# A change to a kernel

A Trainium2 kernel in Tile. Each change is traced through the code before it is run; then its result is given, and at the end why.

## The inputs

From the reference program:

~~~python
D_MODEL = 1024
BATCH = 1
SEQ = 1024
DEPTH = 2
N_MIXERS = 2
N_LRU_LAYERS = (DEPTH + N_MIXERS - 1) // N_MIXERS
N_RWKV_LAYERS = DEPTH // N_MIXERS
D_RNN = 1280
LRU_BLOCKS = 10
LRU_BLOCK = D_RNN // LRU_BLOCKS
CONV_WIDTH = 4
LRU_C = 8.0
LRU_MIN_RAD = 0.9
LRU_MAX_RAD = 0.999
RW_HEAD = 64
RW_HEADS = D_MODEL // RW_HEAD
LORA_DECAY = 64
LORA_AAA = 64
LORA_MV = 32
LORA_GATE = 160
N_SHIFT_MIX = 6
RW_GN_EPS = 64e-5
D_FF = ((8 * D_MODEL // 3 + 255) // 256) * 256
D_PLE = 256
RMS_EPS = 1e-6
_first_inputs = first_inputs
_narrow_inputs = first_inputs
DEPTH_2 = 1
D_MIX = D_MODEL
D_SSM = D_MIX // 2
D_ATTN = D_MIX // 2
SSM_GROUP_CH = 16
SSM_GROUPS = D_SSM // SSM_GROUP_CH
SSM_STATE = 64
HEAD_DIM = 64
N_HEADS = D_ATTN // HEAD_DIM
KV_HEADS = 2
Q_PER_KV = N_HEADS // KV_HEADS
WINDOW = 128
BLOCK = 128
EPS = 1e-6
SPLIT_SIZES = (D_SSM, D_SSM, N_HEADS * HEAD_DIM, KV_HEADS * HEAD_DIM, KV_HEADS * HEAD_DIM, D_ATTN)
D_IN = sum(SPLIT_SIZES)
def setup_inputs(seed=0):
    out = dict(first_inputs(seed))
    for name, value in second_inputs(seed + 1).items():
        if name != "x":
            out[name + "_2"] = value
    return out
def setup_inputs(seed=0):
    import zlib
    import numpy as np
    out = dict(_drawn_inputs(seed))
    spreads = {}
    factors = {'ssm_b_glu_2': 8.0, 'attn_sinks_2': 3.68, 'pl_b_gate_2': 8.0}
    for name, (base, spread) in spreads.items():
        noise = np.random.default_rng([zlib.crc32(name.encode()), seed]).standard_normal(out[name].shape)
        drawn = base * np.exp(spread * noise) if base else spread * noise
        out[name] = jnp.asarray(drawn.astype(out[name].dtype))
    for name, factor in factors.items():
        out[name] = (out[name] * factor).astype(out[name].dtype)
    return out
~~~

## The kernel

This version passes the check below. Parts that the changes do not touch are left out, as marked.

~~~python
from collections import deque
from contextlib import ExitStack
from itertools import chain, islice
import concourse.bass as bass
import concourse.tile as tile
from concourse import mybir
from concourse.masks import make_identity
F32 = mybir.dt.float32
F32R = mybir.dt.float32r
I32 = mybir.dt.int32
AF = mybir.ActivationFunctionType
ALU = mybir.AluOpType
ADD, SUB, MUL, MAX = ALU.add, ALU.subtract, ALU.mult, ALU.max
# ... lines 14 to 16 left out
HALF = 512
# ... lines 18 to 22 left out
class Weights:
    def __init__(self, nc, ctx, tc, bufs=3, raw=2):
        self.nc = nc
        self.raw = ctx.enter_context(tc.tile_pool(name="wraw", bufs=raw))
        self.split = ctx.enter_context(tc.tile_pool(name="wsplit", bufs=bufs))
        self.nraw = raw
# ... lines 29 to 34 left out
    def _load(self, i):
        key, parts, kp, nk, m = self.jobs[i]
        t = self.raw.tile([128, 1024], F32, tag="wr", name="wr")
# ... lines 38 to 42 left out
    def _split(self, i):
        key, parts, kp, nk, m = self.jobs[i]
        t = self.loaded[i]
        hi = self.split.tile([128, 1024], F32R, tag="whi", name="whi")
        lo = self.split.tile([128, 1024], F32R, tag="wlo", name="wlo")
        s = (slice(0, kp), slice(0, nk * m))
        self.nc.scalar.copy(out=hi[s], in_=t[s])
        if kp < 128:
            s = (slice(64, 96), s[1])
            self.nc.vector.tensor_tensor(out=hi[s], in0=t[s], in1=f32(hi[s]), op=SUB)
        else:
            self.nc.vector.tensor_tensor(out=lo[s], in0=t[s], in1=f32(hi[s]), op=SUB)
# ... lines 55 to 79 left out
class Kernel:
# ... lines 81 to 122 left out
    def load_vecs(self, pool):
# ... lines 124 to 134 left out
        total = sum(n for _, n in chunks)
        self.vecs = self.const.tile([128, total], F32, name="vecs")
        base = 0
        for z, (cur, n) in enumerate(chunks):
# ... lines 139 to 150 left out
    def t512(self, tag, bufs=2, dt=F32, n=HALF, pool=None):
# ... lines 152 to 167 left out
    def split(self, hi, lo, src):
        self.nc.scalar.copy(out=hi, in_=src)
        self.nc.vector.tensor_tensor(out=lo, in0=src, in1=f32(hi), op=SUB)
    def split3(self, out, src, q):
        self.nc.scalar.copy(out=out[0:96, :], in_=src[0:96, :])
        r = slice(32 * q, 32 * q + 32)
        self.nc.vector.tensor_tensor(out=out[r, :], in0=src[r, :], in1=f32(out[r, :]), op=SUB)
# ... lines 175 to 179 left out
    def norm_add(self, s, k, half, h=None):
        self.norm_split(s, k, half, h)
        self.norm_sq(s, k, half)
    def norm_split(self, s, k, half, h=None):
# ... lines 184 to 186 left out
        hi = s["pool"][half].tile([128, HALF], F32R, tag=f"hi{k}_{half}", name="hgh")
        lo = s["pool"][half].tile([128, HALF], F32R, tag=f"lo{k}_{half}", name="hgl")
        nc.scalar.activation(out=hi, in_=h, func=AF.Copy, scale=g)
        nc.vector.scalar_tensor_tensor(out=lo, in0=h, scalar=g, in1=f32(hi), op0=MUL, op1=SUB)
# ... lines 191 to 194 left out
        if half not in s["acc"]:
# ... lines 196 to 203 left out
    def norm_rstd(self, s, half):
# ... lines 205 to 208 left out
        nc.scalar.activation(out=r, in_=p, func=AF.Sqrt, scale=1.0 / D, bias=self.epsc)
# ... lines 210 to 224 left out
    def load_x(self, yp):
# ... lines 226 to 229 left out
        for half in range(2):
            for c in range(2):
                for t in range(4):
                    if t < 3:
                        a = yp.tile([128, HALF], F32, tag=f"y{'hl'[c]}{t}_{half}", name="xt")
# ... lines 235 to 239 left out
            if half == 0:
                self.W.prefetch()
                next(vecs)
        for half in range(2):
            for k in range(KD):
# ... lines 245 to 251 left out
                if half == 0 and k == 0:
                    next(vecs)
# ... lines 254 to 256 left out
        yield from vecs
# ... lines 258 to 272 left out
    def hawk_consts(self, pool):
        nc = self.nc
        tt = nc.vector.tensor_tensor
        v10 = lambda n, o=0: self.vecs[:, self.vcol[n] + o:self.vcol[n] + o + 10]
        self.cb = pool.tile([128, 10], F32, name="convb")
        tt(out=self.cb, in0=v10("lru_conv_w"), in1=v10("lru_conv_w", 10), op=ADD)
        for q in (20, 30):
            tt(out=self.cb, in0=self.cb, in1=v10("lru_conv_w", q), op=ADD)
        tt(out=self.cb, in0=self.cb, in1=v10("lru_b_in", 10), op=MUL)
        tt(out=self.cb, in0=self.cb, in1=v10("lru_conv_b"), op=ADD)
# ... lines 283 to 286 left out
        nc.scalar.activation(out=t[0], in_=t[0], func=AF.Exp, scale=-1.0)
# ... lines 288 to 300 left out
    def hawk(self, yp):
        def ht(tag, bufs=2, dt=F32, n=HALF):
# ... lines 303 to 305 left out
        tt, act = nc.vector.tensor_tensor, nc.scalar.activation
# ... lines 307 to 311 left out
        def rec_product(j, half, w):
# ... lines 313 to 317 left out
            R = ht("hR", 2, n=HALF + 3)
            if half == 0:
                nc.vector.tensor_scalar(out=R[:, 0:3], in0=self.ones[:, 0:3], scalar1=self.v("lru_b_in", 10 + j),
                                        scalar2=-1.0, op0=MUL, op1=MUL)
            else:
                nc.vector.tensor_copy(out=R[:, 0:3], in_=st[j, 0]["R"][:, HALF:HALF + 3])
            tt(out=R[:, 3:], in0=p, in1=n0["rstd"][half], op=MUL)
            st[j, half] = {"R": R}
        def rec_conv(j, half):
            R = st[j, half]["R"]
            X = ht("hX", 2)
            cw = self.vcol["lru_conv_w"]
            nc.vector.tensor_scalar(out=X, in0=R[:, 0:HALF], scalar1=self.vecs[:, cw + j:cw + j + 1],
                                    scalar2=self.cb[:, j:j + 1], op0=MUL, op1=ADD)
            for q in range(1, 4):
                c = cw + 10 * q + j
                nc.vector.scalar_tensor_tensor(out=X, in0=R[:, q:q + HALF], scalar=self.vecs[:, c:c + 1],
                                               in1=X, op0=MUL, op1=ADD)
            xh, xl = ht("hxh", 2, F32R), ht("hxl", 2, F32R)
            self.split(xh, xl, X)
            st[j, half].update(X=X, xs=(xh, xl))
# ... lines 339 to 346 left out
        def bd_weights(j):
            t = ht("wb", 1, n=256)
            for q, n in enumerate(("lru_w_gate_a", "lru_w_gate_x")):
# ... lines 350 to 353 left out
        def bd_gates(j, w):
            for half in range(2):
# ... lines 356 to 363 left out
                nc.gpsimd.tensor_tensor(out=s["i"], in0=s["i"], in1=s["X"], op=MUL)
            for half in range(2):
                s = st[j, half]
                act(out=s["b"], in_=s["r"], func=AF.Tanh, scale=self.hc[:, j:j + 1])
        def bd_decay(j):
            for half in range(2):
                s = st[j, half]
                act(out=s["a"], in_=s["r"], func=AF.Exp, scale=self.hc[:, j:j + 1])
                act(out=s["r"], in_=s["a"], func=AF.Square)
                nc.vector.scalar_tensor_tensor(out=s["b"], in0=s["r"], scalar=1.0, in1=s["b"], op0=ADD, op1=MUL)
            for half in range(2):
                b = st[j, half]["b"]
                act(out=b, in_=b, func=AF.Sqrt, scale=-1.0)
# ... lines 377 to 387 left out
        def bd_split(j, half):
            if j < 9:
                yh, yl = (yp.tile([128, HALF], F32R, tag=f"y{q}{j % 3}_{half}", name="y") for q in "hl")
# ... lines 391 to 411 left out
        def out_last(a):
            wq = [self.W.get(("hout", a, q)) for q in range(2)]
            for half in range(2):
                for m in range(8):
                    w = tuple(t[:, :, (m % 4) * 128:(m % 4 + 1) * 128] for t in wq[m // 4])
                    out_rows(a, m, half, w)
                    self.norm_add(self.n1, m, half)
                    yield
                self.norm_done(self.n1, half)
        x = self.load_x(yp)
        for _ in range(8):
            next(x)
        for j in range(11):
            if j < 10:
                w = self.W.get(("hrec", j))
            if j == 0:
                rec(0, 0, w)
                wg = self.W.get(("hgate", 0))
                yield from x
# ... lines 431 to 455 left out
            if j < 10:
                for a, q in self.HO.get(j, ()):
                    yield from outp(a, q)
            else:
                self.n1 = self.norm_begin(self.hg, lambda k: self.v("norm_ffn", k))
                yield from outp(6, 0)
                yield from outp(6, 1)
# ... lines 463 to 465 left out
        yield from out_last(8)
# ... lines 467 to 480 left out
    def ffn(self, i, nin, nout, mp, blocks):
        nc = self.nc
        tt = nc.vector.tensor_tensor
        for (a, e), halves in blocks:
            mid = {}
            for f in range(a, e):
                g = {}
                for u in range(2):
                    w = self.W.get(("fin", i, f, u, halves))
                    for half in halves:
                        p = self.psum()
                        self.mm3(p, w, self.xof(nin, half), 8)
                        self.run_deferred()
                        t = self.t512(f"f{u}_{half}", 1, pool=mp)
                        tt(out=t, in0=p, in1=nin["rstd"][half], op=MUL)
                        if u == 0:
                            nc.scalar.activation(out=t, in_=t, func=AF.Silu)
                            g[half] = t
                        else:
                            tt(out=t, in0=t, in1=g[half], op=MUL)
                            hi = mp.tile([128, HALF], F32R, tag=f"mh{f - a}_{half}", name="mh")
                            lo = mp.tile([128, HALF], F32R, tag=f"ml{f - a}_{half}", name="ml")
                            self.split(hi, lo, t)
                            mid[f - a, half] = (hi, lo)
                        yield
            last = e == 22
            for m in range(8):
                w = self.W.get(("fout", i, a, m, halves))
                for half in halves:
                    p = self.psum()
                    self.mm3(p, w, lambda k: mid[k, half], e - a)
                    self.run_deferred()
                    self.add_h(m, half, p)
                    if last:
                        self.norm_add(nout, m, half)
                        if m == 7:
                            self.norm_done(nout, half)
                    yield
    def load_p(self, r, src, pool, halves=(0, 1)):
        nc = self.nc
        for half in halves:
# ... lines 522 to 524 left out
            for k in range(2):
# ... lines 526 to 528 left out
                hi = pool.tile([128, HALF], F32R, tag=f"ph{k}_{half}", name="ph")
                lo = pool.tile([128, HALF], F32R, tag=f"pl{k}_{half}", name="pl")
                nc.scalar.copy(out=hi, in_=p)
                nc.vector.tensor_tensor(out=lo, in0=p, in1=f32(hi), op=SUB)
# ... lines 533 to 540 left out
    def ple(self, i, nin, pp, fin, halves, last=None, px=None):
        nc = self.nc
        tt = nc.vector.tensor_tensor
        ld = None
        if px is None:
            px = {}
            ld = self.load_p(px, self.i["p"][i, 0], pp, halves)
            next(ld)
        for m in range(8):
# ... lines 550 to 563 left out
            if m == 0 and ld is not None:
                for _ in ld:
# ... lines 566 to 577 left out
    RC = 0.6065306597126334
# ... lines 579 to 594 left out
    def rw_consts(self, pool):
# ... lines 596 to 618 left out
        self.dec = pool.tile([128, 2, 8, 8], F32, name="dec")
# ... lines 620 to 632 left out
        wk, wr, wv = r(i["rw_w_rkv"][0, 1]), r(i["rw_w_rkv"][0, 0]), r(i["rw_w_rkv"][0, 2])
# ... lines 634 to 646 left out
    def rw_shift(self, half, ap):
# ... lines 648 to 653 left out
        for k in range(8):
# ... lines 655 to 664 left out
            nc.gpsimd.tensor_tensor(out=d, in0=x[:, 0:HALF], in1=x[:, 1:], op=SUB)
# ... lines 666 to 680 left out
    def rw_proj(self, half, ap):
# ... lines 682 to 684 left out
        def at(tag, bufs=2, dt=F32, n=HALF):
# ... lines 686 to 690 left out
        for j in range(8):
# ... lines 692 to 694 left out
            nc.scalar.copy(out=t, in_=p)
            act(out=sq, in_=t, func=AF.Square, scale=self.v("rw_k_k", j))
# ... lines 697 to 705 left out
        def lora(name, c, r, f):
# ... lines 707 to 710 left out
            if f is None:
                nc.scalar.copy(out=lo[r, :], in_=p[0:64, :])
# ... lines 713 to 717 left out
        for j in range(8):
# ... lines 719 to 721 left out
            nc.scalar.copy(out=t, in_=p)
# ... lines 723 to 728 left out
        for f in range(4):
            w = [self.W.get(("rv", half, f, 0)), self.W.get(("rv", half, f, 1))]
            for q in range(4):
# ... lines 732 to 740 left out
                nc.scalar.copy(out=vt, in_=p[:, 0:256])
                nc.sync.dma_start(out=self.vD[half * 4 + q, :, f * 256:(f + 1) * 256], in_=vt)
                yield
        x = mix(5)
        for q, m in ((0, 128), (1, 32)):
            w = self.W.get(("rg1", half, q))
            p = self.psum()
            self.mm3(p[0:m, :], w, lambda k: x[k], 8, m=m)
            t = at("kt")
            act(out=t[0:m, :], in_=p[0:m, :], func=AF.Sigmoid)
            nc.sync.dma_start(out=self.sgD[q * 128:q * 128 + m, hs], in_=t[0:m, :])
            yield
    def rw_elem(self, half, ap):
        nc = self.nc
        tt, ts, stt, act = (nc.vector.tensor_tensor, nc.vector.tensor_scalar,
                            nc.vector.scalar_tensor_tensor, nc.scalar.activation)
        gtt = nc.gpsimd.tensor_tensor
        hs = slice(half * HALF, (half + 1) * HALF)
        def at(tag, bufs=2, dt=F32, n=HALF):
            return self.t512(tag, bufs, dt, n, ap)
# ... lines 761 to 767 stand in the diff
                nc.sync.dma_start(out=x[e][r, :], in_=self.loD[halves[e], hs])
            for r in halves:
                nc.sync.dma_start(out=raw[e][r, :], in_=self.i[n][0])
        for e in range(2):
            nc.scalar.copy(out=X[e], in_=x[e])
            nc.scalar.copy(out=W2[e], in_=raw[e])
            r = halves[1 - e]
            tt(out=X[e][r, :], in0=x[e][r, :], in1=f32(X[e][r, :]), op=SUB)
            r = halves[e]
            tt(out=wl[r, :], in0=raw[e][r, :], in1=f32(W2[e][r, :]), op=SUB)
        yield
        lane = None
        v4 = lambda t: t.rearrange("p (a b c) -> p a b c", b=2, c=64)
        v3 = lambda t: t.rearrange("p (a b) -> p a b", b=128)
        def products(j, AR, KB, rk):
            pb = self.psum("g")
            for q in range(4):
                nc.tensor.matmul(pb[:, 2 * q:2 * q + 2], rk[:, q * 128:(q + 1) * 128], self.hsel[:, 0, 0:2],
                                 start=True, stop=True)
# ... lines 787 to 809 left out
        for j in range(8):
            kr, rr, nb = at("kr", 2), at("rr", 1), at("nb", 1)
            nc.sync.dma_start(out=kr, in_=self.kD[j, :, hs])
            nc.sync.dma_start(out=rr, in_=self.rD[j, :, hs])
            for e in range(2):
                nc.sync.dma_start(out=nb[e * 64:(e + 1) * 64, :],
                                  in_=self.rnD[2 * j + e:2 * j + e + 1, hs].to_broadcast([64, HALF]))
            pw, pa = self.psum("g"), self.psum("g")
            js = slice(j * 128, (j + 1) * 128)
            for e, p in enumerate((pw, pa)):
                nc.tensor.matmul(p, W2[e][:, js], X[e], start=True, stop=False)
            for e, p in enumerate((pw, pa)):
                nc.tensor.matmul(p, wl[halves[e], js], X[e][halves[e], :], start=False, stop=True)
            s, c, kk = at("t_s", 1), at("t_c", 1), at("t_k", 1)
            AR = ap.tile([128, 4, 4, 64], F32, tag="AR", name="AR", bufs=2)
            KB = ap.tile([128, 4, 4, 64], F32, tag="KB", name="KB", bufs=2)
            R, K = AR[:, :, 0:4:3, :], KB[:, :, 0:4:3, :]
            A, B = AR[:, :, 1:3, :], KB[:, :, 1:3, :]
            B3 = B.rearrange("p a b c -> p a (b c)")
            act(out=s, in_=pw, func=AF.Sigmoid, bias=self.v("rw_w0", j))
# ... lines 830 to 843 stand in the diff
            gtt(out=B, in0=B, in1=K, op=MUL)
            gtt(out=K, in0=K, in1=v4(kr), op=MUL)
            rk = at("t_r", 2)
            stt(out=rk, in0=rr, scalar=self.v("rw_r_k", j), in1=kr, op0=MUL, op1=MUL)
            gtt(out=R, in0=R, in1=v4(rr), op=MUL)
            nc.sync.dma_start(out=self.arD[half][j], in_=AR.rearrange("p a b c -> p (a b c)"))
            nc.sync.dma_start(out=self.kbD[half][j], in_=KB.rearrange("p a b c -> p (a b c)"))
            yield
            if late:
                products(*late)
                yield
            late = (j, AR, KB, rk)
            if j == 4:
# ... lines 857 to 884 stand in the diff
            nc.vector.tensor_tensor(out=p, in0=N[:, s, s + 1:32].unsqueeze(2).to_broadcast([128, r, c]),
# ... lines 886 to 892 stand in the diff
                              in_=XT[d * 64:(d + 1) * 64])
        nc.sync.dma_start(out=self.t1D[half][:, b * 64:(b + 1) * 64, :].rearrange("t l x -> l t x"), in_=X[0:64])
        yield
    def rw_b(self, half, bp):
        nc = self.nc
        tt = nc.vector.tensor_tensor
        mm = nc.tensor.matmul
        self.lnw = bp.tile([128, D], F32, name="lnw")
        nc.gpsimd.dma_start(out=self.lnw, in_=self.i["rw_ln_w"].to_broadcast([128, D]))
        st = {}
        def odd(t, e, a=0, n=16):
            return t.rearrange("p (h v) -> p h v", v=64)[:, a + e:a + n:2, :]
        def load(c):
            s = st.setdefault(c, {})
            AR = bp.tile([128, 8, 128], F32, tag="AR", name="AR", bufs=2)
            nc.sync.dma_start(out=AR, in_=self.arD[half][:, :, c * 128:(c + 1) * 128].rearrange("j p x -> p j x"))
            KB, src = bp.tile([128, 8, 128], F32, tag="KB", name="KB", bufs=2), self.kbD[half]
            r = self.hp(c % 2)
            nc.sync.dma_start(out=KB[r], in_=src[:, r, c * 128:(c + 1) * 128].rearrange("j p x -> p j x"))
# ... lines 912 to 932 left out
        def merge(cp):
# ... lines 934 to 942 left out
            X = bp.tile([128, 512], F32, tag="mX", name="mX", bufs=1)
            for sd in range(2):
                r = slice(sd * 64 + 32, sd * 64 + 64)
                nc.scalar.copy(out=X[r, :], in_=p[r, :])
            p = pp[:, 1, :]
            for h in range(16):
                for sd in range(2):
                    r = sd * 64
                    mm(p[r:r + 32, h * 32:h * 32 + 32], X[r + 32:r + 64, h * 32:h * 32 + 32],
                       TT[r + 32:r + 64, h, 32:64], start=True, stop=True)
            for sd in range(2):
                r = slice(sd * 64, sd * 64 + 32)
                nc.scalar.copy(out=TT[r, :, 32:64], in_=p[r, :].rearrange("p (h t) -> p h t", t=32))
# ... lines 956 to 970 left out
        def kbt(c):
# ... lines 972 to 974 left out
            for g in range(2):
# ... lines 976 to 978 left out
                nc.scalar.copy(out=s["KT"][:, g * 512:(g + 1) * 512], in_=p)
# ... lines 980 to 987 left out
        for c in range(8):
# ... lines 989 to 992 left out
            G, AR, KT, ST = s["G"], s["AR"], s["KT"], s["ST"]
# ... lines 994 to 998 left out
            for g in range(2):
# ... lines 1000 to 1009 left out
                for e in range(2):
                    (nc.scalar.copy if e == 0 else nc.vector.tensor_copy)(
# ... lines 1012 to 1014 left out
            for g in range(2):
# ... lines 1016 to 1019 left out
                for e in range(2):
                    (nc.scalar.copy if e == 0 else nc.vector.tensor_copy)(out=odd(ST[ru[e], :], e, 8 * g, 8),
# ... lines 1022 to 1024 left out
            for g in range(2):
# ... lines 1026 to 1032 left out
                tt(out=Sv, in0=Sv, in1=self.dec[:, half, c, 4 * g:4 * g + 4].unsqueeze(2).to_broadcast([128, 4, 64]),
# ... lines 1034 to 1044 left out
            for g in range(2):
# ... lines 1046 to 1049 left out
                for e in range(2):
                    nc.scalar.copy(out=odd(Y[self.hp(c % 2), :], e, 8 * g, 8),
# ... lines 1052 to 1061 left out
        for _ in range(7):
# ... lines 1063 to 1068 left out
    def rw_gn(self, half, cp, Y, V, bp):
        nc = self.nc
        tt = nc.vector.tensor_tensor
# ... lines 1072 to 1076 left out
        nc.vector.tensor_reduce(out=m, in_=h3(Y), axis=mybir.AxisListType.X, op=ADD)
        nc.vector.tensor_scalar(out=m, in0=m, scalar1=1.0 / 64, scalar2=None, op0=MUL)
        tt(out=h3(Y), in0=h3(Y), in1=bc(m), op=SUB)
        nc.scalar.activation(out=q, in_=Y, func=AF.Square)
        nc.vector.tensor_reduce(out=m, in_=h3(q), axis=mybir.AxisListType.X, op=ADD)
        nc.scalar.activation(out=m, in_=m, func=AF.Sqrt, scale=1.0 / 64, bias=self.gneps)
        tt(out=Y, in0=Y, in1=self.lnw, op=MUL)
        nc.vector.reciprocal(out=m, in_=m)
        tt(out=h3(Y), in0=h3(Y), in1=bc(m), op=MUL)
        tt(out=Y, in0=Y, in1=V, op=ADD)
        o = bp.tile([128, 8, 128], F32, tag="gq", name="gq", bufs=1)
        pp = self.psum2()
        for g in range(2):
# ... lines 1090 to 1093 left out
            nc.scalar.copy(out=o[:, 4 * g:4 * g + 4, :], in_=p.rearrange("p (j x) -> p j x", x=128))
# ... lines 1095 to 1124 left out
    def rw_c(self, half, op, nout, qs):
        nc = self.nc
        tt = nc.vector.tensor_tensor
# ... lines 1128 to 1131 left out
        for j in range(8):
            if j % 2 == 0 and len(self.qt) <= j // 2:
                next(qs)
            qt = self.qt[j // 2][:, j % 2, :]
            p = self.psum()
            (wh, wl), (w3, _) = (tuple(t[:, 0, j * 128:(j + 1) * 128] for t in a) for a in w)
            pairs = ((wh, sh), (wh, sl), (wl, sh), (w3[0:96], s3[0:96, :]))
            for n, (a, x) in enumerate(pairs):
                nc.tensor.matmul(p, a, x, start=n == 0, stop=n == 3)
            nc.vector.scalar_tensor_tensor(out=qt, in0=qt, scalar=self.v("rw_ln_b", j), in1=p, op0=ADD, op1=MUL)
            hi, lo = (op.tile([128, HALF], F32R, tag=f"{q}{j}_{half}", name="o") for q in ("hi", "lo"))
# ... lines 1143 to 1166 left out
    def acc_exp(self, out, x, tp, shape):
        ts, tt, stt = self.nc.vector.tensor_scalar, self.nc.vector.tensor_tensor, self.nc.vector.scalar_tensor_tensor
# ... lines 1169 to 1172 left out
        ts(out=n, in0=n, scalar1=magic, scalar2=None, op0=SUB)
# ... lines 1174 to 1178 left out
        tt(out=p, in0=p, in1=r, op=MUL)
        tt(out=p, in0=p, in1=r, op=ADD)
# ... lines 1181 to 1183 left out
        tt(out=out, in0=p, in1=ni.bitcast(F32), op=MUL)
    def acc_sincos(self, so, co, z, tp, shape):
        ts, tt, stt = self.nc.vector.tensor_scalar, self.nc.vector.tensor_tensor, self.nc.vector.scalar_tensor_tensor
# ... lines 1187 to 1189 left out
        ts(out=n, in0=n, scalar1=magic, scalar2=None, op0=SUB)
# ... lines 1191 to 1193 left out
        tt(out=w, in0=r, in1=r, op=MUL)
        ts(out=s, in0=w, scalar1=-1.9515295891e-4, scalar2=8.3321608736e-3, op0=MUL, op1=ADD)
        tt(out=s, in0=s, in1=w, op=MUL)
        stt(out=s, in0=s, scalar=-1.6666654611e-1, in1=w, op0=ADD, op1=MUL)
        tt(out=s, in0=s, in1=r, op=MUL)
        tt(out=s, in0=s, in1=r, op=ADD)
        ts(out=c, in0=w, scalar1=2.443315711809948e-5, scalar2=-1.388731625493765e-3, op0=MUL, op1=ADD)
        tt(out=c, in0=c, in1=w, op=MUL)
        stt(out=c, in0=c, scalar=4.166664568298827e-2, in1=w, op0=ADD, op1=MUL)
        tt(out=c, in0=c, in1=w, op=MUL)
# ... lines 1204 to 1207 left out
        ts(out=m, in0=m, scalar1=magic, scalar2=None, op0=SUB)
# ... lines 1209 to 1211 left out
        tt(out=r, in0=a, in1=b, op=ADD)
        ts(out=w, in0=r, scalar1=-1.0, scalar2=1.0, op0=MUL, op1=ADD)
        ts(out=b, in0=m, scalar1=2.0, scalar2=None, op0=ALU.is_equal)
        tt(out=a, in0=a, in1=b, op=ADD)
# ... lines 1216 to 1223 left out
    def cmul(self, out, a, b, t, eng=None):
# ... lines 1225 to 1227 left out
        e(out=out[0], in0=out[0], in1=t, op=SUB)
# ... lines 1229 to 1231 left out
    def s5_prep(self, tp):
        nc, i = self.nc, self.i
        tt, ts = nc.vector.tensor_tensor, nc.vector.tensor_scalar
# ... lines 1235 to 1250 left out
        for _ in range(8):
            yield
        for t, n in ((lr, "ssm_lam_re_2"), (li, "ssm_lam_im_2")):
            raw = raws[n]
            p = self.aux()
            self.pin(nc.tensor.transpose(p[:, 0:16], raw, self.ident[0:16, 0:16]))
# ... lines 1257 to 1267 left out
        tt(out=zr, in0=lr, in1=step, op=MUL)
        tt(out=zi, in0=li, in1=step, op=MUL)
# ... lines 1270 to 1274 left out
        tt(out=pw[1][0], in0=er, in1=cz, op=MUL)
        tt(out=pw[1][1], in0=er, in1=sz, op=MUL)
# ... lines 1277 to 1283 left out
        tt(out=t0, in0=er, in1=er, op=MUL)
        tt(out=self.rho, in0=t0, in1=t0, op=MUL)
# ... lines 1286 to 1290 left out
        tt(out=den, in0=lr, in1=lr, op=MUL)
        tt(out=t0, in0=li, in1=li, op=MUL)
        tt(out=den, in0=den, in1=t0, op=ADD)
# ... lines 1294 to 1296 left out
        tt(out=f[0], in0=nr, in1=lr, op=MUL)
        tt(out=t0, in0=ni, in1=li, op=MUL)
        tt(out=f[0], in0=f[0], in1=t0, op=ADD)
        tt(out=f[1], in0=ni, in1=lr, op=MUL)
        tt(out=t0, in0=nr, in1=li, op=MUL)
        tt(out=f[1], in0=f[1], in1=t0, op=SUB)
        for q in range(2):
            tt(out=f[q], in0=f[q], in1=den, op=MUL)
        for _ in range(8):
            yield
        for a in range(4):
# ... lines 1308 to 1313 left out
            for t, n in zip(cq, ("ssm_c_re_2", "ssm_c_im_2")):
                src = i[n][0].rearrange("g c n -> (g c) n").rearrange("(t r) n -> t r n", r=128)
                raw = tp.tile([128, 128], F32, tag="craw", name="craw", bufs=1)
                for g in range(2):
                    nc.sync.dma_start(out=raw[:, g * 64:(g + 1) * 64], in_=src[a])
                p = self.aux()
                nc.tensor.transpose(p[:, 0:128], raw, self.ident)
# ... lines 1321 to 1325 left out
            for b in range(2):
                yield from self.s5_pairs(tp, 4 * a + 2 * b, [t[:, 2 * b:2 * b + 2] for t in bq],
                                         [t[:, 2 * b:2 * b + 2] for t in cq], f, pw, npi, blk, nblk, dT)
                yield from self.s5_rot(tp, 4 * a + 2 * b, u)
    def s5_pairs(self, tp, p0, bq, cq, f, pw, npi, blk, nblk, dT):
        nc = self.nc
        tt, ts = nc.vector.tensor_tensor, nc.vector.tensor_scalar
# ... lines 1333 to 1343 left out
        of = lambda X, b: [t[:, :, b] for t in X]
# ... lines 1345 to 1351 left out
        for p in range(2):
# ... lines 1353 to 1356 left out
            nc.scalar.copy(out=M[:, 0:2, :], in_=ps[:, 0:256].rearrange("p (a b) -> p a b", b=128))
            for q in range(2):
                nc.scalar.copy(out=M[:, 2 + q, :], in_=f2(XC[q][:, p, 1:5]))
# ... lines 1360 to 1365 left out
            kk = tp.tile([32, 128], F32, tag="kk", name="kk", bufs=1)
            nc.scalar.copy(out=kk, in_=pk[0:32, 0:128])
            tt(out=kk[:, 0:32], in0=kk[:, 0:32], in1=dg, op=ADD)
            nc.vector.memset(M[:, 4, :], 0.0)
            for q in range(4):
                nc.vector.tensor_copy(out=M[32 * q:32 * q + 32, 4, 32 * q:128], in_=kk[:, 0:128 - 32 * q])
# ... lines 1372 to 1398 left out
        for n, c0, tiles in self.B2:
# ... lines 1400 to 1403 left out
        for half in range(2):
            for m in range(4):
                W.add(("glu", half, m), [(0, 4, wglu[:, :, sl(m)])], 128, 4, 128)
        for half in range(2):
            for m in range(8):
                W.add(("b2o", half, m), [(0, 8, wout[:, :, sl(m)])], 128, 8, 128)
        for half in range(2):
# ... lines 1411 to 1421 left out
    def b2_norm_in(self, s, k, half):
# ... lines 1423 to 1426 left out
        if k == 0:
            s["acc2"][half] = self.t512(f"rf{half}", 1, pool=s["npool"])
            nc.scalar.activation(out=s["acc2"][half], in_=h, func=AF.Square, scale=g)
        else:
            q = self.t512("sq")
            nc.scalar.activation(out=q, in_=h, func=AF.Square, scale=g)
# ... lines 1433 to 1436 left out
    def b2_norm_rstd(self, s, half):
        nc = self.nc
        p1, p2 = (self.aux() for _ in range(2))
# ... lines 1440 to 1456 left out
    def b2_proj(self, s, bp, names):
        nc = self.nc
        tt = nc.vector.tensor_tensor
        for n, c0, tiles in self.B2:
            if n not in names:
                continue
            for m in range(tiles):
                w = self.W.get(("b2" + n, m))
                for half in range(2):
# ... lines 1466 to 1474 left out
                    elif n == "k":
                        tt(out=self.KT[0][:, hs], in0=p, in1=rs, op=MUL)
                        for a in range(2):
                            nc.scalar.copy(out=self.KT[1][(1 - a) * 64:(2 - a) * 64, hs],
                                           in_=self.KT[0][a * 64:(a + 1) * 64, hs])
                    elif n == "v":
# ... lines 1481 to 1485 left out
                        nc.scalar.copy(out=self.Vt[:, 4 * half:4 * half + 4, :], in_=p.rearrange("p (a b) -> p a b", b=128))
# ... lines 1487 to 1492 left out
    def u_chunks(self):
        nc = self.nc
        n = 0
        for half in range(2):
            for q in range(4):
                r = slice(32 * q, 32 * q + 32)
                for t in range(4):
                    (nc.scalar.copy if n % 2 else nc.vector.tensor_copy)(
# ... lines 1501 to 1505 left out
    def s5(self, bp):
        nc = self.nc
        tt, gt = nc.vector.tensor_tensor, nc.gpsimd.tensor_tensor
        S2, S1 = [128, 2, 256], [128, 2, 255]
        def states(p):
# ... lines 1511 to 1523 left out
            gt(out=t1[:, 1, :], in0=t1[:, 1, :], in1=t2[:, 0, :], op=SUB)
# ... lines 1525 to 1532 left out
            gt(out=h[:, 0, 1:256], in0=t1[:, 0, 0:255], in1=t2[:, 1, 0:255], op=SUB)
# ... lines 1534 to 1571 left out
    def attn(self, bp):
        nc = self.nc
        tt, ts, stt, act = (nc.vector.tensor_tensor, nc.vector.tensor_scalar,
                            nc.vector.scalar_tensor_tensor, nc.scalar.activation)
        self.attn_consts(bp)
        X = mybir.AxisListType.X
        def scores(n, g):
# ... lines 1579 to 1594 left out
            nc.vector.tensor_reduce(out=mx, in_=sc[:, :, s0:], axis=X, op=MAX)
            tt(out=mx, in0=mx, in1=sink, op=MAX)
            ts(out=nm, in0=mx, scalar1=-1.0, scalar2=None, op0=MUL)
            tt(out=es, in0=sink, in1=mx, op=SUB)
            act(out=es, in_=es, func=AF.Exp)
            for h in range(4):
                act(out=sc[:, h, s0:], in_=sc[:, h, s0:], func=AF.Exp, bias=nm[:, h:h + 1],
# ... lines 1602 to 1606 left out
        def probs(n, g, sc, order):
# ... lines 1608 to 1610 left out
            for h in range(0, 4, 2):
# ... lines 1612 to 1617 left out
                nc.scalar.copy(out=pT[:, h:h + 2, 0:nb, :],
                               in_=p[:, 0:2 * nb * 128].rearrange("p (a b c) -> p a b c", a=2, b=nb))
            return n, g, nb, pT
        def values(n, g, nb, pT):
# ... lines 1622 to 1628 left out
            nc.scalar.copy(out=self.O[:, 2 * g:2 * g + 2, n * 128:(n + 1) * 128],
# ... lines 1630 to 1641 left out
    def mix_in(self, xp, hg, m, half, src, sig=None):
        tt = self.nc.vector.tensor_tensor
# ... lines 1644 to 1647 left out
        tt(out=z, in0=z, in1=src, op=MUL)
        hi, lo = (self.t512(f"{q}{m}_{half}", 1, F32R, pool=hg[half]) for q in ("hi", "lo"))
# ... lines 1650 to 1666 left out
    def b2_out(self, op, s, half):
        nc = self.nc
        stt = nc.vector.scalar_tensor_tensor
        for m in range(8):
# ... lines 1671 to 1674 left out
            for n, k in enumerate(order):
# ... lines 1676 to 1680 left out
            t = self.t512(f"mo{m}_{half}", 1, pool=op)
            nc.scalar.copy(out=t, in_=p)
# ... lines 1683 to 1694 left out
    def b2_res(self, hg, half):
# ... lines 1696 to 1699 left out
        nc.scalar.activation(out=r, in_=p, func=AF.Sqrt, scale=1.0 / D, bias=self.epsc)
        nc.vector.reciprocal(out=r, in_=r)
        for k in range(8):
# ... lines 1703 to 1705 left out
            hi, lo = (self.t512(f"{q}{k}_{half}", 1, F32R, pool=hg[half]) for q in ("hi", "lo"))
# ... lines 1707 to 1710 left out
    def b2_gate(self, px, tp, half):
        nc = self.nc
        tt = nc.vector.tensor_tensor
        for m in range(8):
# ... lines 1715 to 1726 left out
            nc.scalar.copy(out=o, in_=p)
# ... lines 1728 to 1731 left out
    def new_h(self, pool, halves=(0, 1)):
        for k in range(KD):
            for half in halves:
                self.h[k, half] = pool.tile([128, HALF], F32, tag=f"h{k}_{half}", name="h")
# ... lines 1736 to 1740 left out
    def both(*gens):
        gens = [list(g) if isinstance(g, tuple) else [g, 1] for g in gens]
        done = [0.0] * len(gens)
        while gens:
            i = min(range(len(gens)), key=lambda q: (done[q] + 1) / gens[q][1])
            try:
                next(gens[i][0])
                done[i] += 1
                yield
            except StopIteration:
                del gens[i], done[i]
    def pool(self, name, side="left"):
        return self.tc.tile_pool(name=name, bufs=1, reuse_waits="tile", side=side)
    def run(self):
        def go(g):
            for _ in g:
                pass
        with ExitStack() as ctx:
# ... lines 1759 to 1762 left out
            self.block1(go)
    def rw_norm_in(self, k, half):
# ... lines 1765 to 1775 left out
        if k == 7:
            def f():
# ... lines 1778 to 1780 left out
                nc.scalar.activation(out=r, in_=p, func=AF.Sqrt, scale=1.0 / D, bias=self.epsc)
                nc.vector.reciprocal(out=r, in_=r)
            self.deferred.append(f)
    def block1(self, go):
        both, blocks = self.both, self.ffn_blocks
        f0 = [(4 * q, min(4 * q + 4, 22)) for q in range(4)] + [(16, 19), (19, 22)]
        f0 = [blocks(f0[:1], 0, 1) + blocks(f0[1:], 0), blocks(f0[1:2], 1), blocks(f0[2:4], 1), blocks(f0[4:], 1)]
        f1 = [(4 * q, 4 * q + 4) for q in range(4)] + [(16, 19), (19, 22)]
        f1 = [blocks(f1[:2], 0), blocks(f1[2:4], 0), blocks(f1[4:5], 0), blocks(f1[:5], 1), blocks(f1[5:], 0, 1)]
        self.hawk_weights()
        self.ffn_weights(0, f0[0])
        self.ple_weights(0, (0,))
        self.ffn_weights(0, f0[1])
        self.rw_weights_proj(0)
        self.ffn_weights(0, f0[2] + f0[3])
# ... lines 1796 to 1798 left out
        self.ffn_weights(1, f1[0] + f1[1] + f1[2])
        self.rw_weights_c(1)
        self.ffn_weights(1, f1[3] + f1[4])
        self.ple_weights(1, (0, 1))
        self.b2_weights()
        with ExitStack() as es:
# ... lines 1805 to 1810 left out
            with self.pool("y") as yp:
                go(self.hawk(yp))
            n1, n2 = self.n1, self.norm_begin(hg, lambda k: self.v("norm_ple", k))
            with self.pool("mid") as mp, self.pool("s5prep", "right") as sp:
                go(both((self.ffn(0, n1, n2, mp, f0[0]), 104), (self.s5_prep(sp), 138)))
            with self.pool("pp") as pp:
                go(self.ple(0, n2, pp, self.rw_norm_in, (0,)))
            right.close()
            self.rw_consts(right.enter_context(self.pool("rst", "right")))
            xs = ExitStack()
            with self.pool("mid") as mp:
                f = self.ffn(0, n1, n2, mp, f0[1])
                next(f)
                go(both((f, 15), (self.rw_shift(0, xs.enter_context(self.pool("xn", "right"))), 20)))
            psum.close()
            rw, rwb = dict(mm=3, g=3, zy0=1, zy1=1), dict(mm=2, gg=2, zy0=1, zy1=1)
            self.psum_pools(psum, "mm", **rw)
            with self.pool("proj", "right") as pp:
                go(self.rw_proj(0, pp))
# ... lines 1830 to 1836 stand in the diff
                with self.pool("pp") as pp:
                    yield from self.ple(0, n2, pp, self.rw_norm_in, (1,))
            r, n = rest(), 0
            psum.close()
            self.psum_pools(psum, "mm", **rwb)
            with self.pool("rwb", "right") as bp:
                for i, _ in enumerate(self.rw_b(0, bp)):
                    while n < i * 39 / 43:
                        next(r, None)
                        n += 1
            psum.close()
            self.psum_pools(psum, "mm", **rw)
            xp = xs.enter_context(self.pool("xn", "right"))
            with self.pool("sg", "right") as sp:
                self.rw_sg(0, sp)
                go(r)
                left.close()
                hs = ExitStack()
                hg = {0: es.enter_context(self.pool("hg0"))}
                self.new_h(hs.enter_context(self.pool("h0")), (0,))
                n1 = self.norm_begin(hg, lambda k: self.v("norm_ffn", 8 + k))
                n2 = self.norm_begin(hg, lambda k: self.v("norm_ple", 8 + k))
                with self.pool("c0") as cp:
                    q = self.rw_q(0, cp, 4)
                    go(q)
                    c = self.rw_c(0, hg[0], n1, q)
                    for _ in range(6):
                        next(c)
                    self.run_deferred()
                    go(both((c, 12), (self.rw_shift(1, xp), 20)))
            with self.pool("proj") as pp:
# ... lines 1868 to 1874 stand in the diff
                with self.pool("rwb", "right") as bp:
                    f = chain(self.ffn(1, n1, n2, mp, f1[1]), self.ffn(1, n1, n2, mp, f1[2]))
                    go(both((self.rw_b(1, bp), 44), (islice(f, 36), 36)))
                psum.close()
                self.psum_pools(psum, "mm", **rw)
                right.close()
                hg[1] = es.enter_context(self.pool("hg1", "right"))
                b2n = es.enter_context(self.pool("b2n", "right"))
                self.new_h(hs.enter_context(self.pool("h1", "right")), (1,))
                for _ in range(4):
                    next(f)
                cs = ExitStack()
                sp = cs.enter_context(self.pool("sg", "right"))
                self.rw_sg(1, sp)
                q = self.rw_q(1, sp, 2)
                for _ in range(2):
                    next(q)
                go(f)
            psum.close()
            self.psum_pools(es)
            with self.pool("c1") as cp:
                go(self.rw_c(1, cp, n1, q))
            cs.close()
            with self.pool("mid") as mp:
                go(self.ffn(1, n1, n2, mp, f1[3]))
            s = self.b2_norm_begin(hg, b2n)
            with self.pool("pp") as pp:
                with self.pool("mid") as mp:
                    f = self.ffn(1, n1, n2, mp, f1[4])
                    px = {}
                    go(both((self.load_p(px, self.i["p"][1, 0], pp), 3), (f, 16)))
                go(self.ple(1, n2, pp, lambda m, half: self.b2_norm_in(s, m, half), (0, 1),
                            lambda k, half: self.norm_split(s, k, half), px))
            hs.close()
            self.block2(go, s, hg)
    def block2(self, go, s, hg):
        both = self.both
        with ExitStack() as es:
# ... lines 1913 to 1920 left out
            with self.pool("u0", "right") as up:
                self.attn_dist(adp, up)
                self.u0 = [up.tile([128, 4, HALF], F32, name=f"u0_{half}") for half in range(2)]
                go(self.b2_proj(s, bp, ("u",)))
                c = self.u_chunks()
                for _ in range(6):
                    next(f)
                    next(c, None)
                go(c)
            with self.pool("s5", "right") as sp:
                s5 = self.s5(sp)
                next(s5)
                for i, _ in enumerate(s5):
                    if i % 5 in (1, 3):
                        next(f)
            self.O = bp.tile([128, 4, T], F32, name="O", tag="U")
            with self.pool("attn", "right") as sp:
                a = self.attn(sp)
                next(a)
                with self.tc.issue_after(self.s5_last.ins), self.tc.issue_after(self.sc_last.ins):
                    for _ in range(2):
                        next(f)
                n = 0
                for i in a:
                    n += 1
                    if n in (1, 10, 17, 24, 31, 38):
                        next(f)
                    elif n == 46:
                        go(f)
            ab.close()
            self.mx, self.mixed, self.macc = {}, {}, {}
            with self.pool("glu", "right") as xp:
# ... lines 1953 to 1955 left out
                for half in range(2):
                    go(self.b2_mix(xp, hg, half))
# ... lines 1958 to 1964 left out
            go(both((self.b2_out(op, s, 0), 8), (self.load_p(px, self.i["p_2"][0, 0], pp), 3)))
            go(both(self.b2_out(op, s, 1), self.b2_res(hg, 0)))
            go(both(self.b2_gate(px, tp, 0), self.b2_res(hg, 1)))
            go(self.b2_gate(px, tp, 1))
# ... lines 1969 to 1979 left out
def kernel(**inputs):
    import numpy as np
    import concourse.bacc as bacc
    from concourse.bass_utils import run_bass_kernel_spmd
# ... lines 1984 to 1994 left out
~~~

## The check

Each version is built for the chip and then run in the instruction-level simulator with its race detector on. The run must end, and the outputs must be finite and agree with the reference within bounds. A version can fail by a data race, a semaphore race, a deadlock, NaN or inf, wrong values, a read of memory that it has not written, or a refusal by the build. The simulator fills memory that was never written with NaN and refuses most reads of bytes that still belong to an earlier tile. Tile gives a tile its slot at its first write; tiles of one tag take their slots in the order in which the code first writes them, while other ready work may be reordered; a deadlock over slots is found when the kernel is built.

## Change 1, to the kernel above

~~~diff
--- before.py
+++ after.py
@@ -761,7 +761,8 @@
         halves = (slice(0, 64), slice(64, 128))
         X, W2 = (at("xw", 1, F32R), at("xa", 1, F32R)), (at("w2", 1, F32R, 1024), at("a2", 1, F32R, 1024))
         wl = at("w2l", 1, F32R, 1024)
-        raw = [ap.tile([128, 32, 32], F32, tag=t, name=t).rearrange("p a b -> p (a b)") for t in ("lnN", "lnT")]
+        raw = [ap.tile([128, 32, 32], F32, tag=t, name=t, bufs=n).rearrange("p a b -> p (a b)")
+               for t, n in (("lnN", 2), ("lnT", 1))]
         x = [at("t_s", 1), at("t_k", 1)]
         for e, n in ((0, "rw_w2"), (1, "rw_a2")):
             for r in halves:
@@ -830,14 +831,13 @@
             act(out=B, in_=v4(pa), func=AF.Sigmoid, bias=self.v("rw_a0", j))
             nc.vector.tensor_tensor_scan(out=c, data0=self.rst.rearrange("p a b -> p (a b)"), data1=s, initial=0.0,
                                          op0=MUL, op1=ADD)
-            gtt(out=s, in0=c, in1=s, op=SUB)
             act(out=R, in_=v4(c), func=AF.Exp, scale=-self.RC)
             act(out=K, in_=v4(c), func=AF.Exp, scale=self.RC)
-            act(out=A, in_=v4(s), func=AF.Exp, scale=-self.RC)
-            nc.vector.tensor_copy(out=self.dec[:, half, :, j:j + 1].rearrange("p (a b) c -> p a b c", b=2),
+            nc.scalar.copy(out=self.dec[:, half, :, j:j + 1].rearrange("p (a b) c -> p a b c", b=2),
                                   in_=R[:, :, :, 63:64])
             stt(out=kk, in0=kr, scalar=self.v("rw_k_k", j), in1=nb, op0=MUL, op1=MUL)
-            tt(out=A, in0=A, in1=v4(kk), op=MUL)
+            nc.scalar.copy(out=A[:, :, :, 0:1], in_=v4(kk)[:, :, :, 0:1])
+            tt(out=A[:, :, :, 1:64], in0=R[:, :, :, 0:63], in1=v4(kk)[:, :, :, 1:64], op=MUL)
             act(out=v4(nb), in_=B, func=AF.Identity, scale=self.v("rw_k_a", j), bias=self.ka1[:, j:j + 1])
             tt(out=kr, in0=nb, in1=kr, op=MUL)
             stt(out=B3, in0=v3(kk), scalar=-1.0, in1=B3, op0=MUL, op1=MUL)
@@ -857,28 +857,27 @@
                 lane = self.rw_lanes(half, 0, ap)
                 next(lane)
             elif j > 4:
-                for _ in range(11):
-                    next(lane, None)
+                for _ in range(5):
+                    next(lane)
         products(*late)
         yield
         lane = self.rw_lanes(half, 1, ap, lane)
-        for _ in range(2):
-            next(lane)
-            yield
-        yield from lane
+        for n, _ in enumerate(lane):
+            if n % 2 == 0:
+                yield
     def rw_lanes(self, half, b, ap, before=()):
         nc = self.nc
-        N = ap.tile([128, 32, 32], F32, tag="lnN", name="lnN")
-        X = ap.tile([128, 32, 32], F32, tag="lnT", name="lnT")
-        P = ap.tile([128, 256], F32, tag="lnP", name="lnP", bufs=1)
+        N = ap.tile([128, 32, 32], F32, tag="lnN", name="lnN", bufs=2)
         src = self.ntD[half].rearrange("je c s t -> (je c) s t")
         for d in range(2):
             nc.sync.dma_start(out=N[d * 64:(d + 1) * 64],
                               in_=src[b * 64:(b + 1) * 64, d * 32:(d + 1) * 32, d * 32:(d + 1) * 32])
+        yield
+        yield from before
+        X = ap.tile([128, 32, 32], F32, tag="lnT", name="lnT")
+        P = ap.tile([128, 256], F32, tag="lnP", name="lnP", bufs=1)
         nc.gpsimd.memset(X, 0.0)
         nc.gpsimd.memset(X.rearrange("p t x -> p (t x)")[:, 0:1024:33], 1.0)
-        yield
-        yield from before
         for s in range(31):
             r, c = 31 - s, s + 1
             p = P[:, 0:r * c].rearrange("p (t x) -> p t x", x=c)
@@ -886,7 +885,7 @@
                                     in1=X[:, s:s + 1, 0:c].to_broadcast([128, r, c]), op=MUL)
             nc.vector.tensor_tensor(out=X[:, s + 1:32, 0:c], in0=X[:, s + 1:32, 0:c], in1=p, op=ADD)
             yield
-        XT = ap.tile([128, 32, 32], F32, tag="lnN", name="lnN")
+        XT = ap.tile([128, 32, 32], F32, tag="lnN", name="lnN", bufs=2)
         nc.vector.tensor_copy(out=XT, in_=X.rearrange("p t x -> p x t"))
         for d in range(2):
             nc.sync.dma_start(out=self.ttD[32 * d:32 * d + 32, b * 64:(b + 1) * 64, 32 * d:32 * d + 32].rearrange("x l t -> l x t"),
@@ -1830,7 +1829,7 @@
             xs.close()
             with self.pool("mid") as mp:
                 with self.pool("elem", "right") as ep:
-                    go(both((self.rw_elem(0, ep), 50), (self.ffn(0, n1, n2, mp, f0[2]), 32)))
+                    go(both((self.rw_elem(0, ep), 44), (self.ffn(0, n1, n2, mp, f0[2]), 32)))
             def rest():
                 with self.pool("mid") as mp:
                     yield from self.ffn(0, n1, n2, mp, f0[3])
@@ -1868,7 +1867,7 @@
                 go(self.rw_proj(1, pp))
             xs.close()
             with self.pool("mid") as mp, self.pool("elem", "right") as ep:
-                go(both((self.rw_elem(1, ep), 50), (self.ffn(1, n1, n2, mp, f1[0]), 32)))
+                go(both((self.rw_elem(1, ep), 44), (self.ffn(1, n1, n2, mp, f1[0]), 32)))
             with self.pool("mid") as mp:
                 psum.close()
                 self.psum_pools(psum, "mm", **rwb)
~~~

### Trace

1. The diff, hunk by hunk.
   - `raw`: tag `lnN` goes to 2 slots of [128, 32, 32] F32 (4 KiB per partition each); `lnT` is given its 1 slot explicitly.
   - Elementwise body: `gtt(out=s, in0=c, in1=s, op=SUB)` and `act(out=A, in_=v4(s), ...Exp)` go; the `dec` copy moves to ScalarE; A is now built from a ScalarE copy of column 0 and a VectorE product over columns 1 to 63.
   - Lane driving: 5 steps per j instead of 11, no default to `next`; the tail yields on every second lane step.
   - `rw_lanes`: N is loaded before `yield from before`; X, P and their memsets come after it.
   - XT: `bufs=2` on `lnN`.
   - Two `both` weights go from 50 to 44.

2. Are the `raw` slots and names sound? Tile order in tag `lnN` is raw[0], N0, N1, XT0, XT1, and all three creating lines now say `bufs=2`. In `lnT` it is raw[1], X0, X1; `X = ap.tile(... tag="lnT", name="lnT")` takes the pool's default, which `tile_pool(name=name, bufs=1, ...)` makes 1, the same as raw[1]. The comprehension's `n` stays inside the comprehension, so the later `for e, n in ((0, "rw_w2"), ...)` is not disturbed.

3. Does the growth fit? `lnN` adds 4096 bytes per partition to "elem". The rest of that pool is partly visible: xw and xa 4 KiB, three 1024-wide tiles 12, lnT 4, t_s, t_c, t_k 6, kr 4, rr and nb 4, AR and KB 16, t_r 4, lnP 1. What `products` allocates (lines 787 to 809), the constants and the pools open beside it are left out, so no total can be formed. A space refusal stays a residual risk and not a finding.

4. Does the new A have the old value? Old: A = exp(-RC·(c − s))·kk. `tensor_tensor_scan` with MUL then ADD gives c[t] = rst[t]·c[t−1] + s[t], so c[t] − s[t] = rst[t]·c[t−1]. Inside a segment, where rst is 1, that is c[t−1], and exp(-RC·c[t−1]) is R[t−1]. At a segment start, where rst is 0, it is 0, and the factor is 1, leaving kk.
   - The new lines give A[0] = kk[0] and A[t] = R[t−1]·kk[t] for t = 1..63: `in0=R[:, :, :, 0:63]`, `in1=v4(kk)[:, :, :, 1:64]`, 63 elements on each side.
   - t = 1 takes R[0]; t = 32 takes R[31]; t = 63 takes R[62].
   - Is the segment 64? The writing of `self.rst` is left out. `dec` takes `R[:, :, :, 63:64]` as the decay of each of 8 chunks of 64 and `products` works on those chunks; this agrees with a reset every 64 and with nothing else printed.

5. Do the indices of R and A line up? AR is [128, 4, 4, 64]. R is slots 0 and 3 (`0:4:3`), A is slots 1 and 2 (`1:3`). For each a, R's b = 0 is slot 0 and b = 1 is slot 3; A's b = 0 is slot 1 and b = 1 is slot 2; v4(kk) has b = 2 and c = 64. The same b is the same chunk in all three. R and A share no bytes, so the in-place question does not arise; the shift is within one 64-run, from one slot to another.

6. Is R still the plain exponential when A reads it? Program order is: `act(out=R, ...Exp)`, the `dec` copy, `stt(out=kk...)`, the ScalarE copy, the `tt`. The overwrite `gtt(out=R, in0=R, in1=v4(rr), op=MUL)` comes after them in code, on GpSimd. All work on tiles, so the read-then-write pair gets a semaphore from Tile. The same holds for `dec`, read later in `rw_b`. kk is written by `stt` before both new reads, and no later line in the body rewrites kk; `B3` only reads it. Both parts of A cover 0:1 and 1:64, so all 64 columns are written before AR goes to `arD`; no NaN fill is left.

7. Operand legality. The `tt` now has three free dims (4, 2, 63) that cannot be merged; before, A's last two merged. The Trainium skill's page on DVE scalar operands names `s3s3d3_tt` as three 3-D patterns. Does 3-D count the partition? Its SBUF page speaks of one channel count beside the step/count pairs, so partitions come separately; and `gtt(out=R, in0=R, in1=v4(rr))` already needs (4, 2, 64) with steps 256, 192, 1 in the same kind of instruction. All operands are F32 in SBUF from partition 0, so no two quadrants differ. The ScalarE copies have (4, 2, 1), a shape within that of `act(out=R...)`; offsets are whole 4-byte elements. Their neighbours on ScalarE are the K exponential before and `act(out=v4(nb)...)` after; the latter's write over nb follows `stt`'s read of nb, as before. A ScalarE copy waiting on VectorE's `stt` closes no cycle: `stt` needs only kr, nb and the free kk slot.

8. Removing the subtraction: s is now written by the Sigmoid and read by the scan only. Its one slot `t_s` frees earlier; no reader of c − s is printed elsewhere.

9. Lane counts by hand.
   - j = 4: `products(3)` has been emitted, then lane 0 makes one step, loading N0. b = 0 needs je 0..7, that is j 0..3, all emitted.
   - j = 5: five steps, s = 0..4 (the first also does the memsets after an empty `before`). j = 6: s = 5..9. j = 7: s = 10..14.
   - Lane 0 has 31 + 2 yields; 16 are used, so `next(lane)` without default cannot raise.
   - After `products(7)`, lane 1 is created with lane 0 inside. Its first step loads N1; then 16 steps s = 15..30, one after XT0's stores, then lane 1's own 31 + 1. In all 1 + 17 + 32 = 50 steps, run to the end by `enumerate`, with 25 yields.
   - Total of `rw_elem`: 1 + 1 + 14 + 1 + 25 = 42, against the constant 44. `both` uses that number only as a ratio and ends on StopIteration, so nothing is dropped.

10. Do the slots deadlock? N1 is first written while lane 0 still reads N0 up to s = 30.
   - `lnN`: raw[0] in A, N0 in B. raw[0]'s last readers are the W2 copy and the `wl` subtract before the first yield, so N1 takes A without waiting on lane 0. XT0 needs B, and N0's last read at s = 30 stands before XT0's `tensor_copy`. XT1 comes after N1's last read or XT0's stores; either slot comes free from earlier code.
   - With one slot N1 would have waited on N0 whose readers come later; `bufs=2` on N is what closes it.
   - `lnT`: X1's first write is the memset after `yield from before`, which has emitted XT0's copy and the `t1D` store, X0's last readers. raw[1] is dead before X0.
   - `lnP`: P1's first write follows P0's last read at s = 30.

11. Does the altered interleaving upset the weight queue? The printed lines of `rw_elem` call no `self.W.get`; ffn alone takes weights in that `both`, so their order stays. PSUM tags differ too: "g" in the printed lines of `rw_elem`, the default "mm" in ffn.

12. Weighing: no fault followed from the printed lines. The riskiest new access is N1's load into `lnN` while lane 0 is half done; `N = ap.tile(..., tag="lnN", name="lnN", bufs=2)` with X and P moved behind `yield from before` closes it. Next is the shifted read of R, closed by its place before `gtt(out=R...)`. What remains is the 4 KiB of space and the unseen fill of `rst`. The forecast is that the version passes.

Verdict before the run: it passes the check (chance of passing: 88 in 100).

### Result

The version passed the check. It also gave the right result on a Trainium2 chip.

## Why change 1 passed

A near version deadlocked:

~~~text
DeadlockException: Deadlock detected!
Tile lnT_11760 (needed by I-11764, InstMemset from kernel.py::876) is waiting for a slot of tag 'lnT' (without tag= or offset=, a tile's tag is its name) of pool 'elem' (bufs=1); all of that tag's slots are held by lnT_11350.
Tile lnN_11964 (needed by I-11965, InstTensorCopy from kernel.py::888) is waiting for a slot of tag 'lnN' (without tag= or offset=, a tile's tag is its name) of pool 'elem' (bufs=1); all of that tag's slots are held by lnN_11759.
[cut]
~~~

From that version to this one:

~~~diff
--- before.py
+++ after.py
@@ -762,5 +762,6 @@
         X, W2 = (at("xw", 1, F32R), at("xa", 1, F32R)), (at("w2", 1, F32R, 1024), at("a2", 1, F32R, 1024))
         wl = at("w2l", 1, F32R, 1024)
-        raw = [ap.tile([128, 32, 32], F32, tag=t, name=t).rearrange("p a b -> p (a b)") for t in ("lnN", "lnT")]
+        raw = [ap.tile([128, 32, 32], F32, tag=t, name=t, bufs=n).rearrange("p a b -> p (a b)")
+               for t, n in (("lnN", 2), ("lnT", 1))]
         x = [at("t_s", 1), at("t_k", 1)]
         for e, n in ((0, "rw_w2"), (1, "rw_a2")):
@@ -867,15 +868,15 @@
     def rw_lanes(self, half, b, ap, before=()):
         nc = self.nc
-        N = ap.tile([128, 32, 32], F32, tag="lnN", name="lnN")
-        X = ap.tile([128, 32, 32], F32, tag="lnT", name="lnT")
-        P = ap.tile([128, 256], F32, tag="lnP", name="lnP", bufs=1)
+        N = ap.tile([128, 32, 32], F32, tag="lnN", name="lnN", bufs=2)
         src = self.ntD[half].rearrange("je c s t -> (je c) s t")
         for d in range(2):
             nc.sync.dma_start(out=N[d * 64:(d + 1) * 64],
                               in_=src[b * 64:(b + 1) * 64, d * 32:(d + 1) * 32, d * 32:(d + 1) * 32])
+        yield
+        yield from before
+        X = ap.tile([128, 32, 32], F32, tag="lnT", name="lnT")
+        P = ap.tile([128, 256], F32, tag="lnP", name="lnP", bufs=1)
         nc.gpsimd.memset(X, 0.0)
         nc.gpsimd.memset(X.rearrange("p t x -> p (t x)")[:, 0:1024:33], 1.0)
-        yield
-        yield from before
         for s in range(31):
             r, c = 31 - s, s + 1
@@ -885,5 +886,5 @@
             nc.vector.tensor_tensor(out=X[:, s + 1:32, 0:c], in0=X[:, s + 1:32, 0:c], in1=p, op=ADD)
             yield
-        XT = ap.tile([128, 32, 32], F32, tag="lnN", name="lnN")
+        XT = ap.tile([128, 32, 32], F32, tag="lnN", name="lnN", bufs=2)
         nc.vector.tensor_copy(out=XT, in_=X.rearrange("p t x -> p x t"))
         for d in range(2):
~~~

The weak point is the tail of `rw_elem`: lane 1 writes its N before lane 0 has written XT. With `range(5)`, lane 0 has run only s = 0 to 14 when lane 1 starts.

The near version's message gives the two waits of the cycle, and the code gives the links between them. The numbering makes it likely that `lnN_11759` and `lnT_11760` are lane 1's N and X, `lnT_11350` lane 0's X, and `lnN_11964` lane 0's XT. Lane 0's reads of N need no further slot, so they can finish and free it. N1, first written earlier in code than XT0, then takes the only `lnN` slot. XT0 waits for N1. N1's readers need X1. X1's memset waits for X0, which XT0's `tensor_copy` must read first.

The rule is Tile's: tiles of one tag take slots in order of first write. Here `bufs=2` on every `lnN` tile gives N1 the slot of `raw[0]` and XT0 the slot of N0, and X1's first write now stands after `yield from before`. Moving X alone would likely still leave XT0 waiting on N1; two slots alone would likely break the cycle (neither run).

The kernel before the change had one slot, but `range(11)` over j = 5, 6, 7 makes 33 calls, enough to finish lane 0 before lane 1 begins.

The trace in hindsight. Step 10 decided it, with the slot order from step 2. One sentence in it stops at the wrong wait: "With one slot N1 would have waited on N0 whose readers come later". N1 does wait there, but that wait ends and is not the deadlock: the message shows `lnN_11759`, likely N1, holding the slot and XT0 waiting on it, with X1 waiting on X0. Step 10's slot assignment for the passing version stands.

Recounted, step 9 holds: 33 yields in lane 0, 16 used, 50 steps and 25 yields at the tail, 42 in all.

The result settles step 3's open question of space, which rested on left-out lines, step 4's unseen fill of `rst`, and step 7's operand shapes, the chip run included. Step 9's claim about which j lane 0 needs rested on a shape of `ntD` that is not printed.

To carry over. When a change lets one generator start before an earlier one has finished, list each tag's tiles in order of first write, and for each tile that waits check that the holder's last reader does not itself need a tile still waiting.
